# A change to a kernel

A Trainium2 kernel in raw Bass. Each change is traced through the code before it is run; then its result is given, and at the end why.

## The inputs

From the reference program:

~~~python
D_MODEL = 1024
BATCH = 1
SEQ = 256
DEPTH = 1
N_MIXERS = 2
ATT_HEADS = 8
ATT_HEAD_DIM = D_MODEL // ATT_HEADS
MOBA_BLOCK = 256
MOBA_TOPK = 3
MOBA_QUERY_CHUNK = 32
MLSTM_HEADS = 8
MLSTM_DV = D_MODEL // MLSTM_HEADS
MLSTM_DQK = MLSTM_DV // 2
MLSTM_CHUNK = 64
GATE_SOFTCAP = 15.0
D_FF = 4 * D_MODEL
RMS_EPS = 1e-6
N_ATTN_LAYERS = (DEPTH + N_MIXERS - 1) // N_MIXERS
N_MLSTM_LAYERS = DEPTH // N_MIXERS
DEPTH_2 = 2
N_A_LAYERS = DEPTH_2 // 2
N_B_LAYERS = DEPTH_2 - N_A_LAYERS
HGRN_EXPAND = 128
HGRN_HEADS = D_MODEL // HGRN_EXPAND
HGRN_DK = HGRN_EXPAND
HGRN_DV = D_MODEL // HGRN_HEADS
HGRN_D_KEY = HGRN_HEADS * HGRN_DK
HGRN_D_VAL = HGRN_HEADS * HGRN_DV
HGRN_CHUNK = 64
NSA_HEADS = 16
NSA_KV_HEADS = 4
NSA_GROUP = NSA_HEADS // NSA_KV_HEADS
NSA_HEAD_DIM = D_MODEL // NSA_HEADS
NSA_Q_WIDTH = NSA_HEADS * NSA_HEAD_DIM
N_BRANCH = 3
CMP_BLOCK = 32
CMP_STRIDE = 16
CMP_HIDDEN = 256
SEL_BLOCK = 64
N_SELECT = 16
WINDOW = 512
Q_BLOCK = 128
ROPE_THETA = 10000.0
def setup_inputs(seed=0):
    out = dict(first_inputs(seed))
    for name, value in second_inputs(seed + 1).items():
        if name != "x":
            out[name + "_2"] = value
    return out
def setup_inputs(seed=0):
    import zlib
    import numpy as np
    out = dict(_drawn_inputs(seed))
    spreads = {}
    factors = {'ada_b_2': 3.36,
     'norm_mix_2': 8.0,
     'norm_ffn_2': 8.0,
     'hgrn_out_norm_2': 8.0,
     'kv_ada_b_2': 8.0,
     'kv_norm_2': 28.311,
     'nsa_k_norm_2': 28.271,
     'cmp_pos_2': 34.426,
     'nsa_q_norm_2': 28.24}
    for name, (base, spread) in spreads.items():
        noise = np.random.default_rng([zlib.crc32(name.encode()), seed]).standard_normal(out[name].shape)
        drawn = base * np.exp(spread * noise) if base else spread * noise
        out[name] = __import__('jax').numpy.asarray(drawn.astype(out[name].dtype))
    for name, factor in factors.items():
        out[name] = (out[name] * factor).astype(out[name].dtype)
    return out
~~~

## The kernel

This version passes the check below. Parts that the changes do not touch are left out, as marked.

~~~python
from contextlib import ExitStack
import numpy as np
import concourse.bass as bass
from concourse import mybir
F32 = mybir.dt.float32
F32R = mybir.dt.float32r
BF16 = mybir.dt.bfloat16
ALU = mybir.AluOpType
ACT = mybir.ActivationFunctionType
AX = mybir.AxisListType.X
P = 128
T = 256
TT = T // P
D = 1024
KD = D // P
# ... lines 16 to 21 left out
NH, NKV, NG, DN = 16, 4, 4, 64
FFN = -(-8 * D // (3 * 256)) * 256
CB, CS = 32, 16
NCMP = T // CS - CB // CS + 1
CHID = 256
# ... lines 27 to 29 left out
Q_QKV = 0
Q_WO = Q_QKV + N_QKV
Q_FF1 = Q_WO + N_ACC
Q_HIN = Q_FF1 + N_FF1
Q_HOUT = Q_HIN + N_HIN
Q_F2A = Q_HOUT + N_ACC
Q_KV = Q_F2A + N_FF2
Q_NQ = Q_KV + N_KV
Q_CMP = Q_NQ + N_Q
Q_NOUT = Q_CMP + 1
Q_F2B = Q_NOUT + N_ACC
Q_END = Q_F2B + N_FF2
G_HIN = 2 * N_QKV
G_KV = G_HIN + 2 * N_HIN
G_Q = G_KV + 2 * N_KV
G_END = G_Q + 2 * N_Q
# ... lines 46 to 49 left out
M_L0, M_L1, M_L2, M_KV, M_L3, M_END = 0, 6, 12, 18, 22, 28
LCOL = {0: 4 * M_L0, 1: 4 * M_L1, 2: 4 * M_L2, "kv": 4 * M_KV, 3: 4 * M_L3}
VR = {"mix_pre": 0, "ffn_pre": 8, "mix2": 16, "ffn2": 32, "kvn": 48, "c": 56, "pos": 64}
def constants():
    t = np.arange(P)
    ident = np.eye(P, dtype=np.float32)
# ... lines 56 to 82 left out
    bm = (t[:, None] // 16 == np.arange(8)[None, :]).astype(np.float32)
# ... lines 84 to 96 left out
def build(nc, a, out):
    with ExitStack() as ctx:
        def sb(name, shape, dt=F32):
            return ctx.enter_context(nc.sbuf_tensor(name, shape, dt))
        def sem(name):
            return ctx.enter_context(nc.semaphore(name))
        raw = sb("raw", [P, 4, 2048])
# ... lines 104 to 117 left out
        gs = sb("gs", [P, KD])
# ... lines 119 to 124 left out
        mhalf = stat[:, 4:36]
# ... lines 126 to 131 left out
        psum = ctx.enter_context(nc.psum_tensor("psum", [P, 8, 512], F32))
        def cst(name):
            lo, hi_ = SMALL[name]
            return small[:, lo:hi_]
        ident = cst("ident")
        def area(lo, *shape):
            n = int(np.prod(shape))
            v = arena[:, lo:lo + n]
            if len(shape) == 1:
                return v
            names = "abcde"[:len(shape)]
            return v.rearrange(f"p ({' '.join(names)}) -> p {' '.join(names)}", **{k: s for k, s in zip(names, shape)})
# ... lines 144 to 157 left out
        sq = area(1024, 4, T)
# ... lines 159 to 178 left out
        kv = area(0, TT, 6, NKV, DN)
        nq = area(3072, TT, NH, DN)
        nqT = area(5120, 8, T)
        nkT = area(7168, 2, NKV, T)
        nqrT = area(9216, 8, T)
        nt1 = area(11264, 2048)
        kt2 = area(11264, 2, NKV, P)
        fl = area(5120, 2, CB // 2, NCMP, NKV)
        pT2 = area(5120, 2, 384)
# ... lines 188 to 193 stand in the diff
        vbd = area(13872, 2, 8, DN)
        w2s = area(14896, 2, 2, DN)
        wgs = area(15152, KD, 48)
        gat3 = area(15536, TT, 48)
        knb = area(15632, 4, DN)
        nst = area(15888, 192)
# ... lines 200 to 203 left out
        raw_full = [sem(f"raw_full{s}") for s in range(4)]
        hi_ready = [sem(f"hi_ready{s}") for s in range(4)]
        lo_ready = [sem(f"lo_ready{s}") for s in range(4)]
        used = [sem(f"used{s}") for s in range(4)]
        ada_full = [sem(f"ada_full{s}") for s in range(2)]
        ada_used = [sem(f"ada_used{s}") for s in range(2)]
        ada_step, ada_sum, ada_turned, ada_saved = sem("ada_step"), sem("ada_sum"), sem("ada_turned"), sem("ada_saved")
        consts_in, x_in, vec_in = sem("consts_in"), sem("x_in"), sem("vec_in")
        vec_turned, vec_saved, c_ready, ones_set = sem("vec_turned"), sem("vec_saved"), sem("c_ready"), sem("ones_set")
        gain_in, gain_free = sem("gain_in"), sem("gain_free")
        n_sq, n_ms, n_rstd, n_y, n_turned, n_affine, n_hi, n_x = [sem("n_" + s) for s in ("sq", "ms", "rstd", "y", "turned", "affine", "hi", "x")]
        aff_ready = sem("aff_ready")
        p_sq, p_ms, p_rstd, p_res = [sem("p_" + s) for s in ("sq", "ms", "rstd", "res")]
        proj_done, evac_a, evac_d = sem("proj_done"), sem("evac_a"), sem("evac_d")
        acc_done = sem("acc_done")
        up_done, act_done, gate_done, h_turned, h_sq, h_hi, h_lo = [sem(s) for s in ("up_done", "act_done", "gate_done", "h_turned", "h_sq", "h_hi", "h_lo")]
        bg_turned, bg_saved = sem("bg_turned"), sem("bg_saved")
        a_qk, a_qks, a_s, a_m, a_e, a_pt, a_pts, a_o, a_os = [sem("a_" + s) for s in ("qk", "qks", "s", "m", "e", "pt", "pts", "o", "os")]
        t_turned, t_hi, t_x = sem("t_turned"), sem("t_hi"), sem("t_x")
        lev_in, onb_in, dist_in, bias_ready = sem("lev_in"), sem("onb_in"), sem("dist_in"), sem("bias_ready")
        g_a, g_d, g_f = sem("g_a"), sem("g_d"), sem("g_f")
        r_qk, r_qks, r_e, r_ee, r_z, r_k, r_s, r_m, r_am, r_o, r_os = [
# ... lines 226 to 234 stand in the diff
        out_done = sem("out_done")
        def wait(eng, s, v):
            if not isinstance(v, int) or v > 0:
                eng.wait_ge(s, v)
# ... lines 239 to 247 left out
        def _(sp):
            def free_slot(s, n):
                if isinstance(n, int) and n == Q_CMP + 1:
                    sp.wait_ge(used[s], n)
                elif not isinstance(n, int) or n > 0:
                    wait(sp, hi_ready[s], n)
                    wait(sp, lo_ready[s], n)
            def wide(w, s, n, nb, width=512):
                free_slot(s, n)
                v = w.rearrange("(h kt p) n -> h p kt n", h=2, p=P)[s % 2]
                dst = raw[:, s, 0:4 * width].rearrange("p (k n) -> p k n", k=4)
                sp.dma_start(dst, v[:, :, bass.ds(nb * width, width)]).then_inc(raw_full[s], 32)
            def deep(w, s, n, g, kt=2):
                free_slot(s, n)
                v = w.rearrange("(r p) n -> p r n", p=P)
                dst = raw[:, s, 0:kt * D].rearrange("p (k n) -> p k n", k=kt)
                sp.dma_start(dst, v[:, bass.ds(g * kt, kt), :]).then_inc(raw_full[s], 32)
            def gated(w, s, n, fb):
                free_slot(s, n)
                v = w.rearrange("(h kt p) n -> h p kt n", h=2, p=P)[s % 2]
                dst = raw[:, s, :].rearrange("p (k n) -> p k n", k=4)
                sp.dma_start(dst[:, :, 0:256], v[:, :, bass.ds(fb * 256, 256)]).then_inc(raw_full[s], 16)
                sp.dma_start(dst[:, :, 256:512], v[:, :, bass.ds(fb * 256 + FFN, 256)]).then_inc(raw_full[s], 16)
            def ada(w, half, m, nb):
                if not isinstance(m, int) or m > 0:
                    sp.wait_ge(ada_used[half], m)
                v = w.rearrange("(h kt p) n -> h p kt n", h=2, p=P)[half]
                dst = adaw[:, half, :].rearrange("p (k n) -> p k n", k=4)
                sp.dma_start(dst, v[:, :, bass.ds(nb * 512, 512)]).then_inc(ada_full[half], 16)
# ... lines 277 to 341 left out
            for s in range(4):
                wide(a["nsa_w_q_2"][0], s, Q_NQ, s // 2)
                if s < 2:
                    ada(a["ada_w_2"][3], s, M_L3 + 2, 2)
            for s in range(4):
# ... lines 347 to 359 stand in the diff
                mlp2(1, Q_F2B, t)
            mlp2(1, Q_F2B, 10, last=True)
            for i in range(TT):
                sp.wait_ge(p_res, 11 + i)
                sp.dma_start(out[0].rearrange("(i p) d -> p i d", p=P)[:, i, :], res[:, i, :]).then_inc(out_done, 16)
            sp.wait_ge(out_done, 32)
        @block.gpsimd
        def _(pool):
            gp = nc.gpsimd
            chain = Chain(pool, poolc)
# ... lines 370 to 372 left out
            pool.nop().then_inc(ones_set, 1)
            for name, src in (("mix_pre", a["norm_mix_pre"]), ("ffn_pre", a["norm_ffn_pre"]), ("mix2", a["norm_mix_2"]),
                              ("ffn2", a["norm_ffn_2"]), ("c", a["c_2"])):
                r = src.rearrange("l (k p) -> (l k) p", p=P)
                gp.dma_start(vrow1[VR[name]:VR[name] + r.shape[0], :], r).then_inc(vec_in, 16)
            gp.dma_start(vrow1[VR["kvn"]:VR["kvn"] + 8, :], a["kv_norm_2"].rearrange("(k p) -> k p", p=P)).then_inc(vec_in, 16)
            gp.dma_start(vrow1[VR["pos"]:VR["pos"] + 32, :],
                         a["cmp_pos_2"].rearrange("j (a r) d -> (j a) (r d)", r=2)).then_inc(vec_in, 16)
            gp.dma_start(vrow2[0:72, :], a["ada_b_2"][0:3].rearrange("l (k p) -> (l k) p", p=P)).then_inc(vec_in, 16)
            gp.dma_start(vrow2[72:88, :], a["kv_ada_b_2"].rearrange("(k p) -> k p", p=P)).then_inc(vec_in, 16)
            gp.dma_start(vrow2[88:112, :], a["ada_b_2"][3:4].rearrange("l (k p) -> (l k) p", p=P)).then_inc(vec_in, 16)
            gp.dma_start(onb[:], a["hgrn_out_norm_2"][0].partition_broadcast(P)).then_inc(onb_in, 16)
            gp.dma_start(gain_b[:], a["norm_mix_post"][0].partition_broadcast(P)).then_inc(gain_in, 16)
            def rsqrt(src, dst, tmp, n, mean, done):
                chain(gp.tensor_scalar(tmp, src, mean, EPS, ALU.mult, ALU.add))
                gp.tensor_tensor(dst, tmp, n, ALU.pow).then_inc(done, 1)
# ... lines 389 to 397 left out
            gp.dma_start(gain_b[:], a["norm_ffn_post"][0].partition_broadcast(P)).then_inc(gain_in, 16)
# ... lines 399 to 401 left out
            gp.dma_start(lev, a["k_levels"]).then_inc(lev_in, 16)
# ... lines 403 to 405 left out
            for n in range(2 * HH):
# ... lines 407 to 412 left out
                kT = qkTh[h % 2][:, 1, i * P:(i + 1) * P]
                if i == 0:
                    gp.tensor_tensor(ke7[h % 2], ee[0][:, NL, :], kT, ALU.mult)
                gp.tensor_tensor(ke[i][:, 0:NL, :], ee[i][:, 0:NL, :], kT.unsqueeze(1).to_broadcast([P, NL, P]),
                                 ALU.mult).then_inc(r_k, 1)
            pool.wait_ge(r_ms, HH)
            rsqrt(hs[:, 0:16], hs[:, 16:32], hs[:, 32:48], mhalf[:, 0:16], 1.0 / DK, r_rs)
            norm(3)
            norm(4)
# ... lines 422 to 438 stand in the diff
            sc = nc.scalar
            chain = Chain(act, actc)
            def split(s, n, width=2048):
                act.wait_ge(raw_full[s], 32 * n + 32)
                if not isinstance(n, int) or n > 0:
                    act.wait_ge(used[s], n)
                sc.copy(whi[:, s, 0:width], raw[:, s, 0:width]).then_inc(hi_ready[s], 1)
            def norm(k, j, fresh=True):
# ... lines 447 to 453 left out
                else:
                    act.wait_ge(proj_done, G_Q)
                for b in range(4):
                    act.wait_ge(n_affine, 4 * k + b + 1)
                    sc.copy(xhi[:, 2 * b:2 * b + 2, :], xf[:, 2 * b:2 * b + 2, :]).then_inc(n_hi, 1)
# ... lines 459 to 467 left out
            def evac(g, p, dst):
                act.wait_ge(proj_done, g + 1)
                sc.copy(dst, psum[:, 2 * p, 0:dst.shape[-1]]).then_inc(evac_a, 1)
# ... lines 471 to 605 left out
            def mlp2(t, q0, u0, hb, first=False, nxt=2048, last=False):
# ... lines 607 to 609 left out
                for i in range(TT):
                    sc.activation(sil[:, i, :], psum[:, 4 + i, 0:256], ACT.Silu).then_inc(act_done, 1)
# ... lines 612 to 617 left out
                sc.copy(hhi[:, 0:2, :], psum[:, 6, :].rearrange("p (k t) -> p k t", k=2)).then_inc(h_hi, 1)
# ... lines 619 to 626 left out
            for t in range(N_KV):
                for p in range(2):
                    for s in (2 * p, 2 * p + 1):
                        if t == 0:
                            split(s, Q_KV + 1, 1536)
                        elif p == 0:
                            split(s, Q_NQ)
                    evac(G_KV + 2 * t + p, p, kvf[:, 0, (2 * t + p) * 384:(2 * t + p + 1) * 384])
# ... lines 635 to 671 stand in the diff
                        psum[:, 4 + 2 * i:6 + 2 * i, :].rearrange("p b n -> p (b n)")).then_inc(k_["cos"], 1)
            for u in range(2 * NH):
                act.wait_ge(w_m, u + 1)
# ... lines 675 to 691 left out
        def _(v):
            ve = nc.vector
            chain = Chain(v, dve)
            def split(s, n, width=2048):
                v.wait_ge(hi_ready[s], n + 1)
                ve.tensor_tensor(wlo[:, s, 0:width], raw[:, s, 0:width], whi[:, s, 0:width].bitcast(F32),
                                 ALU.subtract).then_inc(lo_ready[s], 1)
            def ada(m, half):
                v.wait_ge(ada_full[half], 16 * m + 16)
                for k in range(4):
                    w = adaw[:, half, k * 512:(k + 1) * 512]
                    c = cact[:, 4 * half + k:4 * half + k + 1]
                    if k:
                        v.wait_ge(ada_step, 6 * m + 3 * half + k)
                    elif half:
                        v.wait_ge(ada_used[0], m + 1)
                    elif not isinstance(m, int) or m > 0:
                        v.wait_ge(ada_turned, m)
                    if half == 0 and k == 0:
                        ins = ve.tensor_scalar(adaacc[:], w, c, None, ALU.mult)
                    else:
                        ins = ve.scalar_tensor_tensor(adaacc[:], w, c, adaacc[:], ALU.mult, ALU.add)
                    ins.then_inc(ada_used[half] if k == 3 else ada_step, 1)
            def ada_save(m, bank=7):
                v.wait_ge(ada_turned, m + 1)
                ve.tensor_copy(adacol[:, bass.ds(m * 4, 4)], psum[:, bank, 0:4]).then_inc(ada_saved, 1)
# ... lines 718 to 733 left out
            def affine(k, j, shift=True):
                for b in range(4):
                    v.wait_ge(n_turned, 4 * j + b + 1)
                    for q in range(2):
                        kt = 2 * b + q
                        src = psum[:, 4 + b, q * T:(q + 1) * T]
# ... lines 740 to 754 left out
            def evac(g, p, dst):
                v.wait_ge(proj_done, g + 1)
                ve.tensor_copy(dst, psum[:, 2 * p + 1, 0:dst.shape[-1]]).then_inc(evac_d, 1)
# ... lines 758 to 769 left out
            def gate_save(k, bank=4):
                v.wait_ge(bg_turned, k + 1)
                ve.tensor_copy(gain_b[:, :], psum[:, bank:bank + 2, :].rearrange("p b n -> p (b n)")).then_inc(bg_saved, 1)
# ... lines 773 to 941 left out
            for t in range(N_KV):
                for p in range(2):
                    for s in (2 * p, 2 * p + 1):
# ... lines 945 to 948 left out
                        if p == 0:
                            ada(M_L3 + 1 + t, s)
                    evac(G_KV + 2 * t + p, p, kvf[:, 1, (2 * t + p) * 384:(2 * t + p + 1) * 384])
                ada_save(M_L3 + 1 + t)
# ... lines 953 to 961 stand in the diff
                    pos = vcol[:, VR["pos"] + 16 * j:VR["pos"] + 16 * j + 16].unsqueeze(2).to_broadcast([P, 16, NKV])
# ... lines 963 to 994 stand in the diff
                ve.tensor_tensor(dst1, x1, cos, ALU.mult)
                chain(ve.tensor_tensor(tmp1, x2, sin, ALU.mult))
                ve.tensor_tensor(dst2, x2, cos, ALU.mult)
# ... lines 998 to 1000 left out
            for i in range(TT):
                for b in range(2):
# ... lines 1003 to 1007 left out
                    sin = rope[:, i, 1, :].unsqueeze(1).to_broadcast([P, NKV, HD])
                    d = nkd[:, i, b, :, 0, :]
                    turn_half(d[:, :, 0:HD], d[:, :, HD:DN], x[:, :, 0:HD], x[:, :, HD:DN], cos, sin,
# ... lines 1011 to 1026 stand in the diff
            v.wait_ge(k_["qn"], 1)
            v.wait_ge(k_["kT"], 1)
            for i in range(TT):
                cos = rope[:, i, 0, :].unsqueeze(1).to_broadcast([P, NH, HD])
                sin = rope[:, i, 1, :].unsqueeze(1).to_broadcast([P, NH, HD])
# ... lines 1032 to 1038 stand in the diff
            ng = nst[:, 128:160].rearrange("p (i h) -> p i h", i=2)
            for i in range(TT):
                x = pc[:, i, :, 0:NCMP]
                for r in range(2):
                    ins = ve.tensor_tensor(pc[:, i, r:NH:2, 0:NCMP],
                                           psum[:, 2 * i + r, 0:128].rearrange("p (h c) -> p h c", c=16)[:, :, 0:NCMP],
                                           cm[:, 0, i, :].unsqueeze(1).to_broadcast([P, NH // 2, NCMP]), ALU.add)
                chain(ins)
# ... lines 1047 to 1052 stand in the diff
                chain(ve.tensor_tensor(x, x, cm[:, 1, i, :].unsqueeze(1).to_broadcast([P, NH, NCMP]), ALU.mult))
                chain(ve.tensor_reduce(ng[:, i, :], x, AX, ALU.add))
            chain(ve.tensor_scalar(ng, ng, 1e-30, None, ALU.max))
            chain(ve.reciprocal(ng, ng))
            v.wait_ge(k_["gs"], 1)
            chain(ve.tensor_tensor(ng, ng, gat3[:, :, 0:NH], ALU.mult))
            for i in range(TT):
# ... lines 1060 to 1065 stand in the diff
                    m = nst[:, 8 * (u % 2):8 * (u % 2) + 8]
                    v.wait_ge(w_s, u + 1)
                    if u >= 2:
                        v.wait_ge(w_e, u - 1)
                    ve.tensor_reduce(m[:, 0:1], psum[:, u % 2, 0:P], AX, ALU.max, negate=True)
                    ve.tensor_reduce(m[:, 1:2], psum[:, u % 2, P:384], AX, ALU.max, negate=True).then_inc(w_m, 1)
                if 1 <= w <= 2 * NH:
# ... lines 1073 to 1076 left out
                    wait(v, w_os, u - 1)
# ... lines 1078 to 1083 left out
                if 2 <= w:
# ... lines 1085 to 1092 left out
                        v.wait_ge(w_os, u)
                    for i in range(TT):
                        ins = ve.scalar_tensor_tensor(ob2[:, i, hq, :], psum[:, 4 + u % 2, i * DN:(i + 1) * DN],
# ... lines 1096 to 1101 stand in the diff
                ada_save(M_L3 + b)
            mods(3, VR["ffn2"] + 8, M_END)
            split(0, Q_F2B)
# ... lines 1105 to 1116 left out
        def _(pe):
            te = nc.tensor
            def mm(dst, lhsT, rhs, start=True, stop=True, open_=False):
                return te.matmul(dst, lhsT, rhs, start=start, stop=stop, skip_group_check=open_)
# ... lines 1121 to 1125 left out
            def norm(j, ada_upto=0, gates=0):
                wait(pe, ada_saved, ada_upto)
# ... lines 1128 to 1145 left out
            def item_ready(s, n):
                pe.wait_ge(lo_ready[s], n + 1)
            def project(n, g, width=512):
                for p in range(2):
                    if not isinstance(g, int) or g >= 2:
                        pe.wait_ge(evac_a, g + p - 1)
                        pe.wait_ge(evac_d, g + p - 1)
                    for half in range(2):
                        s = 2 * p + half
                        item_ready(s, n)
                        for i in range(TT):
                            for k in range(4):
                                kt = 4 * half + k
                                ins = three(psum[:, 2 * p + i, 0:width], xhi[:, kt, i * P:(i + 1) * P], xlo[:, kt, i * P:(i + 1) * P],
                                            s, k * width, width, kt == 0, kt == KD - 1)
# ... lines 1161 to 1167 stand in the diff
                        for f in range(2):
                            for k in range(2):
                                kt = 2 * s + k
# ... lines 1171 to 1176 stand in the diff
                pe.wait_ge(ada_used[1], m + 1)
                for c in range(4):
                    ins = mm(psum[:, bank, c:c + 1], adaacc[:, c * P:(c + 1) * P], ones[:])
                ins.then_inc(ada_turned, 1)
            def gate(key, k, bank=4):
                pe.wait_ge(aff_ready, ("order", 0, 1, 2, "kv", 3).index(key))
                for kt in range(KD):
                    c = LCOL[key] + 16 + kt
                    ins = mm(psum[:, bank + kt // 4, (kt % 4) * P:(kt % 4 + 1) * P], adacol[:, c:c + 1].to_broadcast([P, P]), ident)
                ins.then_inc(bg_turned, 1)
# ... lines 1187 to 1192 left out
            te.transpose(psum[:, 0, 128:240], vrow2[0:112, :], ident[0:112, 0:112]).then_inc(vec_turned, 1)
            pe.wait_ge(ones_set, 1)
            norm(0)
            pe.wait_ge(n_x, 4)
# ... lines 1197 to 1201 left out
            pe.wait_ge(evac_a, G_HIN)
            pe.wait_ge(evac_d, G_HIN)
            for h in range(H1 + 3):
# ... lines 1205 to 1212 left out
                if 1 <= h <= H1:
# ... lines 1214 to 1220 left out
                    mm(psum[:, 2 + g % 2, P:384], x[:, P:T], x[:, T:2 * T], False, True, True).then_inc(a_s, 1)
# ... lines 1222 to 1229 left out
                if 3 <= h:
# ... lines 1231 to 1236 left out
                    mm(o[:, 0:P], pT1[:, g % 2, 0:P], vv[:, 0, :])
                    mm(o[:, P:T], pT1[:, g % 2, P:T], vv[:, 0, :], True, False)
                    mm(o[:, P:T], pT1[:, g % 2, T:384], vv[:, 1, :], False, True).then_inc(a_o, 1)
# ... lines 1240 to 1246 stand in the diff
                for s in range(2):
                    item_ready(s, n)
                    for i in range(TT):
# ... lines 1250 to 1253 left out
                    ins.then_inc(used[s], 1)
                pe.wait_ge(used[1], n + 1)
                pe.nop().then_inc(up_done, 1)
            def down(n, kts, last=False, slots=(2, 3)):
                for s in slots:
# ... lines 1259 to 1265 left out
                    ins.then_inc(used[s], 1)
            def hidden1(t):
                pe.wait_ge(act_done, 2 * t + 2)
                for b in range(2):
                    if b == 1:
                        pe.wait_ge(ada_saved, t + 1)
# ... lines 1272 to 1326 left out
            def scores(n):
# ... lines 1328 to 1333 left out
                if i == 1:
                    wait(pe, r_os, h)
                    mm(psum[:, 7, 0:P], ke7[h % 2], qe[1][:, NL, :])
                mm(psum[:, 6, 384:512], qkTh[h % 2][:, 1, i * P:(i + 1) * P], qkTh[h % 2][:, 0, i * P:(i + 1) * P]).then_inc(r_s, 1)
            def outputs(h):
# ... lines 1339 to 1342 left out
                mm(psum[:, 7, 2 * P:3 * P], x[:, 2, :], hin[:, 2, 0, c], False, True).then_inc(r_o, 1)
# ... lines 1344 to 1355 left out
            pe.wait_ge(r_ee, 2 * HH)
            gate(0, 0, 1)
            outputs(HH - 1)
# ... lines 1359 to 1365 stand in the diff
            pe.wait_ge(n_x, 16)
            def mlp2_hidden(t, gb):
                pe.wait_ge(gate_done, 2 * t + (gb + 2))
# ... lines 1369 to 1372 left out
            def mlp2(q0, u0, hb, gb, m0=None):
# ... lines 1374 to 1378 left out
                with pe.Fori(1, N_FF2) as t:
# ... lines 1380 to 1382 left out
                    if m0 is not None:
                        pe.wait_ge(ada_saved, t + m0)
# ... lines 1385 to 1388 left out
                pe.wait_ge(used[3], q0 + N_FF2)
                pe.nop().then_inc(acc_done, 1)
            mlp2(Q_F2A, U_F2A, HT_F2A, 0, M_L2)
            norm(4, ada_upto=M_L3 + 1)
            pe.wait_ge(n_x, 20)
            for t in range(N_KV):
# ... lines 1395 to 1404 stand in the diff
                        for r in range(2):
# ... lines 1406 to 1436 stand in the diff
            for j in range(2):
                ins = mm(psum[:, 5 + j, 0:DN], selv[0:60, j, :], kcv[0:60, 1, :])
# ... lines 1439 to 1468 stand in the diff
                for hq in range(NH):
                    r = 64 * (hq % 2)
# ... lines 1471 to 1476 stand in the diff
                    ins = te.transpose(psum[:, 2, (2 * i + j) * P:(2 * i + j + 1) * P],
# ... lines 1478 to 1489 stand in the diff
                    hq, b = u // 2, u % 2
                    r = 64 * (hq % 2)
                    if u >= 2:
                        pe.wait_ge(w_e, u - 1)
                    kT = nkT[r:r + 64, b, hq // NG, :]
                    mm(psum[:, u % 2, 0:384], identb[:], causb[:], True, False, True)
                    mm(psum[:, u % 2, 0:P], nqrT[r:r + 64, hq // 2, 0:P], kT[:, 0:P], False, False, True)
                    mm(psum[:, u % 2, P:384], nqrT[r:r + 64, hq // 2, P:T], kT, False, True, True).then_inc(w_s, 1)
# ... lines 1498 to 1505 left out
                if 2 <= w:
# ... lines 1507 to 1515 left out
                    mm(o[:, 0:DN], pT2[:, u % 2, 0:P], vv[:, 0, :])
                    mm(o[:, DN:2 * DN], pT2[:, u % 2, P:T], vv[:, 0, :], True, False)
                    mm(o[:, DN:2 * DN], pT2[:, u % 2, T:384], vv[:, 1, :], False, True).then_inc(w_o, 1)
# ... lines 1519 to 1528 stand in the diff
            norm(5, gates=4)
            pe.wait_ge(n_x, 28)
            mlp2(Q_F2B, U_F2B, HT_F2B, 22)
# ... lines 1532 to 1548 left out
~~~

## The check

Each version is built for the chip and then run in the instruction-level simulator with its race detector on. The run must end, and the outputs must be finite and agree with the reference within bounds. A version can fail by a data race, a semaphore race, a deadlock, NaN or inf, wrong values, a read of memory that it has not written, or a refusal by the build. The simulator fills memory that was never written with NaN and refuses most reads of bytes that still belong to an earlier tile.

## Change 1, to the kernel above

~~~diff
--- before.py
+++ after.py
@@ -188,6 +188,7 @@
         nqr = area(9216, TT, NH, DN)
         nkd = area(9216, TT, 2, NKV, 2, DN)
         hid = area(13312, 2, 2, NCMP * NKV)
+        hidt = area(16080, 2, CHID)
         kcv = area(13552, 2, DN)
         kcd = area(13680, 2, DN)
         kcT = area(13808, NCMP * NKV)
@@ -226,9 +227,9 @@
             sem("r_" + s) for s in ("qk", "qks", "e", "ee", "z", "k", "s", "m", "am", "o", "os")]
         g_hi, g_lo, ml_ready, s_zero = sem("g_hi"), sem("g_lo"), sem("ml_ready"), sem("s_zero")
         r_ms, r_rs, r_n = sem("r_ms"), sem("r_rs"), sem("r_n")
-        nsa_in = sem("nsa_in")
+        nsa_in, knb_in = sem("nsa_in"), sem("knb_in")
         dve, actc, poolc = sem("dve_chain"), sem("act_chain"), sem("pool_chain")
-        k_ = {n: sem("k_" + n) for n in ("even", "evens", "flat", "hid", "hids", "kc", "kcs", "sq", "rs", "kcd", "kct", "kcts",
+        k_ = {n: sem("k_" + n) for n in ("even", "evens", "flat", "hid", "hidst", "hidT", "hids", "kc", "kcs", "sq", "rs", "kcd", "kct", "kcts",
                                          "vb", "vbs", "krope", "kT", "kTs", "g", "gs", "qsq", "qrs", "qn", "qT", "qTs", "qr", "qrT", "qrTs",
                                          "cs", "cm", "ce", "cp", "cT", "cTs", "co", "cos")}
         w_s, w_m, w_e, w_pt, w_pts, w_o, w_os = [sem("w_" + s) for s in ("s", "m", "e", "pt", "pts", "o", "os")]
@@ -347,13 +348,13 @@
                 free_slot(s, Q_CMP)
                 sp.dma_start(raw[:, s, :].rearrange("p (k n) -> p k n", k=8),
                              a["cmp_w1_2"][s // 2].rearrange("(g k p) n -> g p k n", g=2, p=P)[s % 2]).then_inc(raw_full[s], 32)
-            ada(a["ada_w_2"][3], 0, M_L3 + 3, 3)
-            ada(a["ada_w_2"][3], 1, M_L3 + 3, 3)
+            for b in (3, 4):
+                ada(a["ada_w_2"][3], 0, M_L3 + b, b)
+                ada(a["ada_w_2"][3], 1, M_L3 + b, b)
             for s in range(4):
                 deep(a["nsa_w_out_2"][0], s, Q_NOUT, s)
-            for b in (4, 5):
-                ada(a["ada_w_2"][3], 0, M_L3 + b, b)
-                ada(a["ada_w_2"][3], 1, M_L3 + b, b)
+            ada(a["ada_w_2"][3], 0, M_L3 + 5, 5)
+            ada(a["ada_w_2"][3], 1, M_L3 + 5, 5)
             gated(a["ffn_w_in_2"][1], 0, Q_F2B, 0)
             gated(a["ffn_w_in_2"][1], 1, Q_F2B, 0)
             with sp.Fori(0, 10) as t:
@@ -422,17 +423,17 @@
             pool.wait_ge(n_x, 24)
             pool.wait_ge(n_turned, 20)
             with nc.allow_non_contiguous_dma(reason="small operands"):
+                gp.dma_start(knb[:, 0:3, :], a["nsa_k_norm_2"].rearrange("j d -> (j d)").partition_broadcast(P)
+                             .rearrange("p (j d) -> p j d", d=DN)).then_inc(knb_in, 16)
+                gp.dma_start(knb[:, 3, :], a["nsa_q_norm_2"][0].partition_broadcast(P)).then_inc(knb_in, 16)
+                gp.dma_start(wgs, a["nsa_w_q_2"][0].rearrange("(k p) n -> p k n", p=P)[:, :, D:D + 48]).then_inc(nsa_in, 16)
                 gp.dma_start(w2s, a["cmp_w2_2"].rearrange("j (h p) d -> p j h d", p=P)).then_inc(nsa_in, 16)
-                gp.dma_start(wgs, a["nsa_w_q_2"][0].rearrange("(k p) n -> p k n", p=P)[:, :, D:D + 48]).then_inc(nsa_in, 16)
-                gp.dma_start(knb[:, 0:3, :], a["nsa_k_norm_2"].rearrange("j d -> (j d)").partition_broadcast(P)
-                             .rearrange("p (j d) -> p j d", d=DN)).then_inc(nsa_in, 16)
-                gp.dma_start(knb[:, 3, :], a["nsa_q_norm_2"][0].partition_broadcast(P)).then_inc(nsa_in, 16)
             pool.wait_ge(k_["sq"], 1)
             rsqrt(nst[:, 16:32], nst[:, 32:48], nst[:, 48:64], mhalf[:, 0:16], 1.0 / DN, k_["rs"])
             pool.wait_ge(k_["sq"], 2)
+            rsqrt(nst[:, 64:96], nst[:, 96:128], nst[:, 128:160], mhalf[:, 0:32], 1.0 / DN, k_["rs"])
+            pool.wait_ge(k_["sq"], 3)
             rsqrt(nst[0:60, 0:1], nst[0:60, 1:2], nst[0:60, 2:3], mhalf[0:60, 0:1], 1.0 / DN, k_["rs"])
-            pool.wait_ge(k_["sq"], 3)
-            rsqrt(nst[:, 64:96], nst[:, 96:128], nst[:, 128:160], mhalf[:, 0:32], 1.0 / DN, k_["rs"])
             norm(5)
         @block.scalar
         def _(act):
@@ -635,37 +636,41 @@
             norm(5, None, fresh=False)
             for s in (2, 3):
                 split(s, Q_NQ)
+            act.wait_ge(k_["even"], 1)
+            sc.copy(kt2.rearrange("p j h m -> p j (h m)"), psum[:, 5:7, :]).then_inc(k_["evens"], 1)
             nqf = area(3072, TT, D)
             for p in range(2):
                 evac(G_Q + p, p, nqf[:, 0, p * 512:(p + 1) * 512])
-            act.wait_ge(k_["g"], 1)
-            sc.activation(gat3, psum[:, 4, 0:96].rearrange("p (i n) -> p i n", i=2), ACT.Sigmoid).then_inc(k_["gs"], 1)
-            act.wait_ge(k_["even"], 1)
-            sc.copy(kt2.rearrange("p j h m -> p j (h m)"), psum[:, 5:7, :]).then_inc(k_["evens"], 1)
-            act.wait_ge(k_["hid"], 1)
-            sc.activation(hid.rearrange("p j h c -> p (j h c)"), psum[:, 7, 0:240], ACT.Silu).then_inc(k_["hids"], 1)
-            for s in range(4):
-                act.nop().then_inc(hi_ready[s], 1)
-                split(s, Q_NOUT)
             act.wait_ge(evac_d, G_END)
             act.wait_ge(evac_a, G_END)
             act.wait_ge(k_["krope"], 1)
             sc.activation(nt1, nqf.rearrange("p i n -> p (i n)"), ACT.Square).then_inc(k_["qsq"], 1)
+            act.wait_ge(k_["g"], 1)
+            sc.activation(gat3, psum[:, 4, 0:96].rearrange("p (i n) -> p i n", i=2), ACT.Sigmoid).then_inc(k_["gs"], 1)
             act.wait_ge(k_["kT"], 1)
             for b in range(4):
                 sc.copy(nkT.rearrange("p b h t -> p (b h) t")[:, 2 * b:2 * b + 2, :],
                         psum[:, b, :].rearrange("p (k t) -> p k t", k=2)).then_inc(k_["kTs"], 1)
-            for j, (src, dst, b0) in enumerate((("qT", nqT, 0), ("qrT", nqrT, 4))):
+            def turned_save(src, dst, b0):
                 act.wait_ge(k_[src], 1)
                 for b in range(4):
                     sc.copy(dst[:, 2 * b:2 * b + 2, :],
                             psum[:, b0 + b, :].rearrange("p (k t) -> p k t", k=2)).then_inc(k_[src + "s"], 1)
+            act.wait_ge(k_["hid"], 1)
+            sc.activation(hidt[0:60, :, :], psum[0:60, 7, :].rearrange("p (j n) -> p j n", j=2), ACT.Silu).then_inc(k_["hidst"], 1)
+            turned_save("qT", nqT, 0)
+            act.wait_ge(k_["hidT"], 1)
+            sc.copy(hid.rearrange("p j h c -> p (j h c)"), psum[:, 4, 128:368]).then_inc(k_["hids"], 1)
+            for s in range(4):
+                act.nop().then_inc(hi_ready[s], 1)
+                split(s, Q_NOUT)
             act.wait_ge(k_["cm"], 1)
             for i in range(TT):
                 last = sc.activation(pc[:, i, :, 0:NCMP], pc[:, i, :, 0:NCMP], ACT.Exp)
             last.then_inc(k_["ce"], 1)
             act.wait_ge(k_["cT"], 1)
             sc.copy(pcT.rearrange("p j t -> p (j t)"), psum[:, 2, :]).then_inc(k_["cTs"], 1)
+            turned_save("qrT", nqrT, 4)
             act.wait_ge(k_["co"], 1)
             for i in range(TT):
                 sc.copy(ob2[:, i, :, :].rearrange("p h d -> p (h d)"),
@@ -953,9 +958,6 @@
             low(5)
             for s in (2, 3):
                 split(s, Q_NQ)
-            nqf = area(3072, TT, D)
-            for p in range(2):
-                evac(G_Q + p, p, nqf[:, 1, p * 512:(p + 1) * 512])
             v.wait_ge(k_["evens"], 1)
             for j in range(2):
                 for c in range(NCMP):
@@ -963,32 +965,16 @@
                     ins = ve.tensor_tensor(fl[:, j, :, c, :], kt2[:, j, :, 8 * c:8 * c + 16].rearrange("p h a -> p a h"), pos, ALU.add)
             ins.then_inc(k_["flat"], 1)
             v.wait_ge(k_["flat"], 1)
-            v.wait_ge(nsa_in, 64)
             v.wait_ge(evac_a, G_Q)
             v.wait_ge(evac_d, G_Q)
-            kk = kv[:, :, 2:6:2, :, :]
             k2 = nt1[:, 0:1024].rearrange("p (i b h d) -> p i b h d", i=2, b=2, h=4)
             for i in range(TT):
                 for b in range(2):
                     ins = ve.tensor_tensor(k2[:, i, b], kv[:, i, 2 + 2 * b], kv[:, i, 2 + 2 * b], ALU.mult)
             chain(ins)
             ve.tensor_reduce(nst[:, 16:32], nt1[:, 0:1024].rearrange("p (g d) -> p g d", d=DN), AX, ALU.add).then_inc(k_["sq"], 1)
-            v.wait_ge(k_["kc"], 1)
-            ve.tensor_copy(kcv[0:60, :, :], psum[0:60, 4, 256:384].rearrange("p (j d) -> p j d", j=2)).then_inc(k_["kcs"], 1)
-            v.wait_ge(k_["kcs"], 1)
-            chain(ve.tensor_tensor(kcd[0:60, 0, :], kcv[0:60, 0, :], kcv[0:60, 0, :], ALU.mult))
-            ve.tensor_reduce(nst[0:60, 0:1], kcd[0:60, 0, :], AX, ALU.add).then_inc(k_["sq"], 1)
-            v.wait_ge(k_["rs"], 2)
-            for j in range(2):
-                ins = ve.scalar_tensor_tensor(kcd[0:60, j, :], kcv[0:60, 0, :], nst[0:60, 1:2], knb[0:60, 0, :], ALU.mult, ALU.mult)
-            ins.then_inc(k_["kcd"], 1)
-            v.wait_ge(k_["vb"], 1)
-            for j in range(2):
-                ins = ve.tensor_tensor(vbd[:, j, :, :], psum[:, 5 + j, 0:DN].unsqueeze(1).to_broadcast([P, 8, DN]),
-                                       cst("bm").unsqueeze(2).to_broadcast([P, 8, DN]), ALU.mult)
-            ins.then_inc(k_["vbs"], 1)
-            v.wait_ge(k_["kct"], 1)
-            ve.tensor_copy(kcT[:, :], psum[:, 7, 256:316]).then_inc(k_["kcts"], 1)
+            v.wait_ge(k_["rs"], 1)
+            v.wait_ge(knb_in, 32)
             rope = cst("rope").rearrange("p (i j d) -> p i j d", i=2, j=2)
             HD = DN // 2
             def turn_half(dst1, dst2, x1, x2, cos, sin, tmp1):
@@ -1011,16 +997,13 @@
                               nt1[:, 1024:1024 + NKV * HD].rearrange("p (h d) -> p h d", h=NKV))
                     ins = ve.tensor_copy(nkd[:, i, b, :, 1, :], d)
             ins.then_inc(k_["krope"], 1)
-            for s in range(4):
-                v.nop().then_inc(lo_ready[s], 1)
-                split(s, Q_NOUT)
-            ada(M_L3 + 3, 0)
-            ada(M_L3 + 3, 1)
-            ada_save(M_L3 + 3, 4)
+            nqf = area(3072, TT, D)
+            for p in range(2):
+                evac(G_Q + p, p, nqf[:, 1, p * 512:(p + 1) * 512])
+            chain(ve.tensor_scalar(knb[:, 3, :], knb[:, 3, :], DN ** -0.5, None, ALU.mult))
             v.wait_ge(k_["qsq"], 1)
             ve.tensor_reduce(nst[:, 64:96], nt1.rearrange("p (g d) -> p g d", d=DN), AX, ALU.add).then_inc(k_["sq"], 1)
-            chain(ve.tensor_scalar(knb[:, 3, :], knb[:, 3, :], DN ** -0.5, None, ALU.mult))
-            v.wait_ge(k_["rs"], 3)
+            v.wait_ge(k_["rs"], 2)
             qg = nq.rearrange("p i h d -> p (i h) d")
             chain(ve.tensor_tensor(qg, qg, nst[:, 96:128].unsqueeze(2).to_broadcast([P, 2 * NH, DN]), ALU.mult))
             ve.tensor_tensor(qg, qg, knb[:, 3, :].unsqueeze(1).to_broadcast([P, 2 * NH, DN]), ALU.mult).then_inc(k_["qn"], 1)
@@ -1032,7 +1015,22 @@
                 turn_half(nqr[:, i, :, 0:HD], nqr[:, i, :, HD:DN], nq[:, i, :, 0:HD], nq[:, i, :, HD:DN], cos, sin,
                           nt1[:, 512 * i:512 * i + 512].rearrange("p (h d) -> p h d", h=NH))
             v.nop().then_inc(k_["qr"], 1)
-            gate_save(2)
+            v.wait_ge(k_["kc"], 1)
+            ve.tensor_copy(kcv[0:60, :, :], psum[0:60, 7, 0:128].rearrange("p (j d) -> p j d", j=2)).then_inc(k_["kcs"], 1)
+            v.wait_ge(k_["kcs"], 1)
+            chain(ve.tensor_tensor(kcd[0:60, 0, :], kcv[0:60, 0, :], kcv[0:60, 0, :], ALU.mult))
+            ve.tensor_reduce(nst[0:60, 0:1], kcd[0:60, 0, :], AX, ALU.add).then_inc(k_["sq"], 1)
+            v.wait_ge(k_["vb"], 1)
+            for j in range(2):
+                ins = ve.tensor_tensor(vbd[:, j, :, :], psum[:, 5 + j, 0:DN].unsqueeze(1).to_broadcast([P, 8, DN]),
+                                       cst("bm").unsqueeze(2).to_broadcast([P, 8, DN]), ALU.mult)
+            ins.then_inc(k_["vbs"], 1)
+            v.wait_ge(k_["rs"], 3)
+            for j in range(2):
+                ins = ve.scalar_tensor_tensor(kcd[0:60, j, :], kcv[0:60, 0, :], nst[0:60, 1:2], knb[0:60, 0, :], ALU.mult, ALU.mult)
+            ins.then_inc(k_["kcd"], 1)
+            v.wait_ge(k_["kct"], 1)
+            ve.tensor_copy(kcT[:, :], psum[:, 7, 256:316]).then_inc(k_["kcts"], 1)
             cm = cst("cmask").rearrange("p (j i c) -> p j i c", j=2, i=2)
             v.wait_ge(k_["cs"], 1)
             chain(ve.memset(pc, 0.0))
@@ -1047,6 +1045,10 @@
                 chain(ve.tensor_reduce(ng[:, i, :], x, AX, ALU.max))
                 ins = ve.tensor_tensor(x, x, ng[:, i, :].unsqueeze(2).to_broadcast([P, NH, NCMP]), ALU.subtract)
             ins.then_inc(k_["cm"], 1)
+            gate_save(2)
+            for s in (0, 1):
+                v.nop().then_inc(lo_ready[s], 1)
+                split(s, Q_NOUT)
             v.wait_ge(k_["ce"], 1)
             for i in range(TT):
                 x = pc[:, i, :, 0:NCMP]
@@ -1060,6 +1062,9 @@
                 x = pc[:, i, :, 0:NCMP]
                 ins = ve.tensor_tensor(x, x, ng[:, i, :].unsqueeze(2).to_broadcast([P, NH, NCMP]), ALU.mult)
             ins.then_inc(k_["cp"], 1)
+            ada(M_L3 + 3, 0)
+            ada(M_L3 + 3, 1)
+            ada_save(M_L3 + 3, 3)
             for w in range(2 * NH + 2):
                 if w < 2 * NH:
                     u = w
@@ -1096,6 +1101,9 @@
                                                       m[:, 4 + i:5 + i], ob2[:, i, hq, :], ALU.mult, ALU.add)
                     ins.then_inc(w_os, 1)
             turn(2)
+            for s in (2, 3):
+                v.nop().then_inc(lo_ready[s], 1)
+                split(s, Q_NOUT)
             for b in (4, 5):
                 ada(M_L3 + b, 0)
                 ada(M_L3 + b, 1)
@@ -1161,7 +1169,7 @@
                         ins.then_inc(used[s], 1)
                     pe.wait_ge(used[2 * p + 1], n + 1)
                     pe.nop().then_inc(proj_done, 1)
-            def accumulate(n, k_acc):
+            def accumulate(n, m=None):
                 for s in range(4):
                     item_ready(s, n)
                     for i in range(TT):
@@ -1171,6 +1179,8 @@
                                 ins = three(psum[:, 2 * i + f, :], xhi[:, kt, i * P:(i + 1) * P], xlo[:, kt, i * P:(i + 1) * P],
                                             s, k * D + f * 512, 512, kt == 0, kt == KD - 1)
                     ins.then_inc(used[s], 1)
+                    if s == 2 and m is not None:
+                        ada(m)
                 pe.wait_ge(used[3], n + 1)
                 pe.nop().then_inc(acc_done, 1)
             def ada(m, bank=7):
@@ -1240,7 +1250,7 @@
             pe.wait_ge(a_os, H1)
             turn(0, ob1)
             pe.wait_ge(t_x, 4)
-            accumulate(Q_WO, 0)
+            accumulate(Q_WO)
             norm(1)
             pe.wait_ge(n_x, 8)
             def up(n, u):
@@ -1359,7 +1369,7 @@
             turn(1, hin[:, 0, :, :], r_n)
             pe.wait_ge(bg_saved, 1)
             pe.wait_ge(t_x, 8)
-            accumulate(Q_HOUT, 2)
+            accumulate(Q_HOUT)
             pe.wait_ge(p_res, 6)
             gate(1, 1)
             norm(3, gates=2)
@@ -1395,10 +1405,9 @@
                 project(Q_KV + t, G_KV + 2 * t, 384)
                 wait(pe, ada_saved, M_L3 + 1 + t)
                 ada(M_L3 + 1 + t)
-            pe.wait_ge(evac_a, G_Q)
-            pe.wait_ge(evac_d, G_Q)
-            pe.wait_ge(n_x, 24)
-            project(Q_NQ, G_Q)
+            pe.wait_ge(evac_a, G_KV + 3)
+            pe.wait_ge(evac_d, G_KV + 3)
+            pe.wait_ge(n_affine, 24)
             for j in range(2):
                 for h in range(NKV):
                     for i in range(TT):
@@ -1406,31 +1415,58 @@
                             ins = mm(psum[64 * r:64 * r + 64, 5 + j, h * P + i * 64:h * P + i * 64 + 64],
                                      kv[:, i, j, h, :], ident[:, r:P:2])
             ins.then_inc(k_["even"], 1)
-            pe.wait_ge(nsa_in, 64)
+            pe.wait_ge(n_x, 24)
+            project(Q_NQ, G_Q)
+            pe.wait_ge(nsa_in, 32)
             for i in range(TT):
                 for k in range(KD):
                     for x in (xhi, xlo):
                         ins = mm(psum[:, 4, 48 * i:48 * i + 48], x[:, k, i * P:(i + 1) * P].bitcast(F32), wgs[:, k, :],
                                  k == 0 and x is xhi, k == KD - 1 and x is xlo)
             ins.then_inc(k_["g"], 1)
+            def compress(j):
+                for k in range(16):
+                    w1 = raw[:, 2 * j + k // 8, :].rearrange("p (k n) -> p k n", k=8)[:, k % 8, :]
+                    ins = mm(psum[0:60, 7, j * CHID:(j + 1) * CHID], fl[:, j, k, :, :].rearrange("p c h -> p (c h)"), w1, k == 0, k == 15)
+                    if k % 8 == 7:
+                        ins.then_inc(used[2 * j + k // 8], 1)
             pe.wait_ge(k_["flat"], 1)
             for s in range(4):
                 pe.wait_ge(raw_full[s], 32 * Q_CMP + 32)
-            for j in range(2):
-                for hh in range(2):
-                    for k in range(16):
-                        w1 = raw[:, 2 * j + k // 8, :].rearrange("p (k n) -> p k n", k=8)[:, k % 8, hh * P:(hh + 1) * P]
-                        ins = mm(psum[:, 7, (2 * j + hh) * 60:(2 * j + hh + 1) * 60], w1,
-                                 fl[:, j, k, :, :].rearrange("p c h -> p (c h)"), k == 0, k == 15)
-                        if hh == 1 and k % 8 == 7:
-                            ins.then_inc(used[2 * j + k // 8], 1)
+            compress(0)
+            pe.wait_ge(evac_a, G_END)
+            pe.wait_ge(evac_d, G_END)
+            pe.wait_ge(k_["krope"], 1)
+            for b in range(2):
+                for h in range(NKV):
+                    for i in range(TT):
+                        x = b * NKV + h
+                        ins = te.transpose(psum[:, x // 2, (x % 2) * T + i * P:(x % 2) * T + (i + 1) * P],
+                                           nkd[:, i, b, h, :, :].rearrange("p r d -> p (r d)"), ident)
+            ins.then_inc(k_["kT"], 1)
+            compress(1)
             pe.wait_ge(used[3], Q_CMP + 1)
             pe.nop().then_inc(k_["hid"], 1)
-            pe.wait_ge(k_["hids"], 1)
+            def queries(src, x, b0, dst):
+                pe.wait_ge(k_[src], 1)
+                for a2 in range(8):
+                    for i in range(TT):
+                        ins = te.transpose(psum[:, b0 + a2 // 2, (a2 % 2) * T + i * P:(a2 % 2) * T + (i + 1) * P],
+                                           x[:, i, 2 * a2:2 * a2 + 2, :].rearrange("p h d -> p (h d)"), ident)
+                ins.then_inc(k_[dst], 1)
+            pe.wait_ge(k_["kTs"], 4)
+            queries("qn", nq, 0, "qT")
+            pe.wait_ge(k_["hidst"], 1)
             pe.wait_ge(k_["gs"], 1)
             for j in range(2):
                 for hh in range(2):
-                    ins = mm(psum[0:60, 4, 256 + 64 * j:320 + 64 * j], hid[:, j, hh, :], w2s[:, j, hh, :], hh == 0, hh == 1)
+                    x = 2 * j + hh
+                    ins = te.transpose(psum[:, 4, 128 + x * 60:188 + x * 60], hidt[0:60, j, hh * P:(hh + 1) * P], ident[0:60, 0:60])
+            ins.then_inc(k_["hidT"], 1)
+            pe.wait_ge(k_["hids"], 1)
+            for j in range(2):
+                for hh in range(2):
+                    ins = mm(psum[0:60, 7, 64 * j:64 * j + 64], hid[:, j, hh, :], w2s[:, j, hh, :], hh == 0, hh == 1)
             ins.then_inc(k_["kc"], 1)
             pe.wait_ge(k_["kcs"], 1)
             selv = cst("selv").rearrange("p (h m) -> p h m", h=2)
@@ -1439,30 +1475,6 @@
             ins.then_inc(k_["vb"], 1)
             pe.wait_ge(k_["kcd"], 1)
             te.transpose(psum[:, 7, 256:316], kcd[0:60, :, :].rearrange("p j d -> p (j d)"), ident[0:60, 0:60]).then_inc(k_["kct"], 1)
-            ada(M_L3 + 3, 4)
-            pe.wait_ge(k_["krope"], 1)
-            for b in range(2):
-                for h in range(NKV):
-                    for i in range(TT):
-                        x = b * NKV + h
-                        ins = te.transpose(psum[:, x // 2, (x % 2) * T + i * P:(x % 2) * T + (i + 1) * P],
-                                           nkd[:, i, b, h, :, :].rearrange("p r d -> p (r d)"), ident)
-            ins.then_inc(k_["kT"], 1)
-            for j, (src, x, b0) in enumerate((("qn", nq, 0), ("qr", nqr, 4))):
-                pe.wait_ge(k_[src], 1)
-                if j == 0:
-                    pe.wait_ge(k_["kTs"], 4)
-                else:
-                    pe.wait_ge(k_["kcts"], 1)
-                    pe.wait_ge(k_["vbs"], 1)
-                    pe.wait_ge(ada_saved, M_L3 + 4)
-                for a2 in range(8):
-                    for i in range(TT):
-                        ins = te.transpose(psum[:, b0 + a2 // 2, (a2 % 2) * T + i * P:(a2 % 2) * T + (i + 1) * P],
-                                           x[:, i, 2 * a2:2 * a2 + 2, :].rearrange("p h d -> p (h d)"), ident)
-                ins.then_inc(k_["qT" if j == 0 else "qrT"], 1)
-            pe.wait_ge(k_["qrTs"], 4)
-            gate(2, 2)
             pe.wait_ge(k_["qTs"], 4)
             pe.wait_ge(k_["kcts"], 1)
             for i in range(TT):
@@ -1471,6 +1483,11 @@
                     ins = mm(psum[:, 2 * i + hq % 2, hq // 2 * 16:hq // 2 * 16 + NCMP], nqT[r:r + 64, hq // 2, i * P:(i + 1) * P],
                              kcT[r:r + 64, :].rearrange("p (c h) -> p h c", h=NKV)[:, hq // NG, :])
             ins.then_inc(k_["cs"], 1)
+            pe.wait_ge(k_["vbs"], 1)
+            gate(2, 2)
+            pe.wait_ge(bg_saved, 3)
+            pe.wait_ge(ada_saved, M_L3 + 3)
+            queries("qr", nqr, 4, "qrT")
             pe.wait_ge(k_["cp"], 1)
             for i in range(TT):
                 for j in range(2):
@@ -1478,12 +1495,13 @@
                                        pc[:, i, 8 * j:8 * j + 8, :].rearrange("p h c -> p (h c)"), ident)
             ins.then_inc(k_["cT"], 1)
             pe.wait_ge(k_["cTs"], 1)
-            pe.wait_ge(k_["vbs"], 1)
-            pe.wait_ge(bg_saved, 3)
+            pe.wait_ge(k_["qrTs"], 4)
             for i in range(TT):
                 for j in range(2):
                     ins = mm(psum[:, 4 + 2 * i + j, :], pcT[:, 2 * i + j, :], vbd[:, j, :, :].rearrange("p h d -> p (h d)"))
             ins.then_inc(k_["co"], 1)
+            ada(M_L3 + 3, 3)
+            pe.wait_ge(ada_saved, M_L3 + 4)
             for w in range(2 * NH + 2):
                 if w < 2 * NH:
                     u = w
@@ -1519,10 +1537,9 @@
             pe.wait_ge(w_os, 2 * NH)
             turn(2, ob2.rearrange("p i h d -> p i (h d)"))
             pe.wait_ge(t_x, 12)
-            accumulate(Q_NOUT, 4)
-            for b in (4, 5):
-                wait(pe, ada_saved, M_L3 + b)
-                ada(M_L3 + b)
+            accumulate(Q_NOUT, M_L3 + 4)
+            pe.wait_ge(ada_saved, M_L3 + 5)
+            ada(M_L3 + 5)
             pe.wait_ge(p_res, 10)
             pe.wait_ge(ada_saved, M_END)
             gate(3, 3)
~~~

### Trace

1. The hunks in order:
   - Areas: `hidt = area(16080, 2, CHID)` takes columns 16080 to 16591.
   - Semaphores: `knb_in`, `k_["hidst"]` and `k_["hidT"]` are new.
   - SP: the `ada` loads for b = 3 and 4 now both come before the four `deep` loads of Q_NOUT. The load for b = 5 comes after.
   - Pool: the small DMAs are reordered (knb on `knb_in`, wgs and w2s on `nsa_in`), and the second and third rsqrt swap.
   - ACT: `evens` comes earlier, silu goes to `hidt`, `hid` is copied from bank 4, the Q_NOUT splits come after `hids`, and the qrT save comes after `cTs`.
   - DVE: the G_Q evacuation moves behind `krope`, and the kc/vb/kct block behind `qr`. `gate_save(2)` and splits 0 and 1 follow `cm`, `ada(M_L3+3)` follows `cp`, and splits 2 and 3 follow `turn(2)`.
   - PE: `accumulate(n, m)` can run an ada inside. `even` precedes the Q projection. `compress` writes bank 7 with 60 rows. Transposes of `hidt` go to bank 4. The gate, query and ada order changes.

2. `hidt` ends at column 16592, and `nst` ends at 16080, so the two do not overlap. The arena's declared width and lines 200 to 203 are left out, so the bound cannot be formed here.

3. Is `even` too early with `pe.wait_ge(evac_a, G_KV + 3)`? The kv row has 6*4*64 = 1536 columns in groups of 384, so N_KV = 2 and G_Q = G_KV + 4. The count G_KV+3 means that groups 0 to 2 are saved. `kv[:, i, j, h, :]` with j < 2 reads columns 0 to 511, which lie in groups 0 and 1. It writes banks 5 and 6, and `n_affine` >= 24 puts it behind the affine reads. Closed by the group arithmetic.

4. Does the Q projection overwrite unsaved banks? `project` waits for G_Q-1 at p = 0 and G_Q at p = 1 on both evac semaphores. DVE evacuates after `krope`. PE writes `kT` into banks 0 to 3 only after `pe.wait_ge(evac_d, G_END)`. Between them PE writes bank 4 (gates) and bank 7 (`compress(0)`). `compress(0)` needs `k_["flat"]`, which follows DVE's earlier `ada_save` out of bank 7. This closes.

5. Operands of `compress`: lhsT is 128 by 60, rhs is 128 by 256 fp32, and the output is 60 partitions by 256 columns, inside one 2 KiB bank. The start at j = 1 clears the bank's bits, but group 0 is complete and its data stays, as the Trainium skill's PSUM page states. `used` rises at k = 7 and 15 for slots 2j and 2j+1, once each, to Q_CMP+1. Legal.

6. Small DMAs: `pe.wait_ge(nsa_in, 32)` is the full total of wgs plus w2s, and `v.wait_ge(knb_in, 32)` is the full total of the two knb loads. The DMA page says that only the full count means all the data has landed, and both waits are full totals. The rsqrt order 1, q, kc matches DVE's `rs` waits 1, 2, 3 and its `sq` increments.

7. Hidden path: ACT reads bank 7 into `hidt` and raises `hidst`. PE waits for `hidst` and `gs`, then transposes to bank 4, columns 128 to 367. ACT copies them to `hid`, and PE waits for `hids` before writing bank 7, columns 0 to 127. `fl` (5120 to 7039) lies under `nqT`, but ACT writes `nqT` only after `k_["hid"]`, which follows both compress calls. This closes.

8. SP order against the ada consumer. SP runs `ada(..., 0, M_L3 + b, b)` for b = 3, then b = 4, then `deep(..., s, Q_NOUT, s)`. With M_L3 = 22 these are m = 25 and m = 26, and `ada` holds `sp.wait_ge(ada_used[half], m)`. DVE raises `ada_used[half]` once per `ada(m, half)`. The KV loop runs `ada(M_L3 + 1 + t, s)` for t = 0 and 1, so m = 24 is the last and both counts stand at 25. The load for m = 25 passes. The load for m = 26 needs `ada_used[0]` >= 26, so DVE must have finished `ada(25, 0)`.

9. When does DVE reach `ada(M_L3 + 3, 0)`? Its printed place is after the `k_["cp"]` increment. Before it stand `gate_save(2)`, then `for s in (0, 1): v.nop()...; split(s, Q_NOUT)`, then `v.wait_ge(k_["ce"], 1)`. The split waits for `hi_ready[0]` >= Q_NOUT + 1. Q_NOUT is Q_CMP + 1. ACT's splits through Q_NQ leave the count at Q_CMP, its nop makes it Q_NOUT, and only the real `split(0, Q_NOUT)` gives Q_NOUT + 1.

10. Can ACT do that split? It begins with `act.wait_ge(raw_full[s], 32 * n + 32)`, with n = Q_NOUT. The compression load brings slot 0 to 32*Q_CMP + 32 = 32*Q_NOUT. The missing 32 comes only from `deep(..., 0, Q_NOUT, 0)`. On SP that stands behind the m = 26 wait of step 8.

11. The cycle: SP waits at m = 26 for DVE's `ada(25, 0)`. DVE waits in `split(0, Q_NOUT)` for ACT. ACT waits for `raw_full[0]` from SP's `deep`. Could the other side of `free_slot` or a different order break it? `free_slot(0, Q_NOUT)` would pass on `used[0]`, but SP never reaches it. ACT also sits in these splits ahead of `cm` and `ce`, so even without DVE's own splits, `cp` and the ada after it would not come. The earlier order had `deep` before the load for b = 4, so ACT was supplied. The diff removes the earlier DVE `ada(M_L3 + 3, 0)` and shows no replacement ahead of the split.

12. Remaining places, briefly. PE's `gate(2, 2)` writes banks 4 and 5 after `hids` and `vbs`. `queries("qr", ...)` waits for `bg_saved` 3 and comes after the `kcts` wait. `co` waits for `cTs` and `qrTs`. PE would stop at `pe.wait_ge(k_["cp"], 1)`. In the tail, `accumulate(Q_NOUT, M_L3 + 4)` puts ada(26) after slot 2, and DVE's splits 2 and 3 precede that ada. That part has no cycle, but it is not reached.

13. Weighing: steps 3 to 7 found no race or bad value ahead of the stop. The arena width is unseen. The three-engine cycle of step 11 depends on fixed counts and in-order queues, so it holds on every schedule. The forecast is a deadlock among SP, ACT and DVE around the output-weight loads.

Verdict before the run: it deadlocks (chance of passing: 3 in 100).

### Result

The version deadlocked.

~~~text
DeadlockException: Deadlock detected!
simulate(): machine quiescent with 16 timeline(s) still parked — deadlock:
  Core 0: SP waits for DVE, DVE waits for ACT, ACT waits for SP.
  The program has branches, so an instruction said to be still to come may never run.
  Core 0: SP is stuck at I-533 (DMACopy, kernel.py:277): ada_used0 (Sem118) is 25 and must be >= 26. DVE I-2921 (TensorScalarPtr, kernel.py:718) would add 1, but comes 17 instructions after I-2891, where DVE is stuck; 2 more instructions would add to it.
  Core 0: DVE is stuck at I-2891 (TensorTensor, kernel.py:702): hi_ready0 (Sem104) is 32 and must be >= 33. ACT I-1439 (TensorCopy, kernel.py:446) would add 1, but comes 1 instruction after I-1438, where ACT is stuck; 3 more ins
~~~

## Trying a fix

Steps 8 to 11 found this: SP's `ada_used0` 25 of 26 is the m = 26 load, DVE's `hi_ready0` 32 of 33 its `split(0, Q_NOUT)`; the text for ACT is cut. `for b in (3, 4):` set it off. The `deep` loads must precede that load.

~~~diff
--- before.py
+++ after.py
@@ -349,11 +349,11 @@
                 sp.dma_start(raw[:, s, :].rearrange("p (k n) -> p k n", k=8),
                              a["cmp_w1_2"][s // 2].rearrange("(g k p) n -> g p k n", g=2, p=P)[s % 2]).then_inc(raw_full[s], 32)
-            for b in (3, 4):
+            ada(a["ada_w_2"][3], 0, M_L3 + 3, 3)
+            ada(a["ada_w_2"][3], 1, M_L3 + 3, 3)
+            for s in range(4):
+                deep(a["nsa_w_out_2"][0], s, Q_NOUT, s)
+            for b in (4, 5):
                 ada(a["ada_w_2"][3], 0, M_L3 + b, b)
                 ada(a["ada_w_2"][3], 1, M_L3 + b, b)
-            for s in range(4):
-                deep(a["nsa_w_out_2"][0], s, Q_NOUT, s)
-            ada(a["ada_w_2"][3], 0, M_L3 + 5, 5)
-            ada(a["ada_w_2"][3], 1, M_L3 + 5, 5)
             gated(a["ffn_w_in_2"][1], 0, Q_F2B, 0)
             gated(a["ffn_w_in_2"][1], 1, Q_F2B, 0)
~~~

The `deep` loads now need only `used` at Q_NOUT, which the compress calls give, so ACT and DVE pass their splits. DVE then reaches `ada(25, 0)`, whose load is already issued, and that frees the m = 26 load; m = 27 follows `ada(26)` in the tail. No count or space changes. The remaining risk is a fault behind the stop: the late qrT save, bank 3 for ada(25), or ada(26) inside `accumulate`. Their printed waits close. Chance of passing: 88 in 100.

The patched version passed the check.

The pass confirms that issuing the `deep` loads before m = 26 removes the deadlock; it was not run on a chip. It cures the fault with no added wait, giving up only the early issue of the b = 4 load. "The `deep` loads must precede that load" is too strong: by the printed waits, DVE's two `ada(M_L3 + 3, ...)` calls ahead of `split(s, Q_NOUT)` would also free it. No run tested the other hunks one by one.

## Why change 1 failed

The deciding rule comes from the code's waits and is borne out by both runs: on an in-order queue, a load that waits for a buffer holds back every load queued after it, so the increment that frees the buffer must not depend on one of those. Before the change DVE's ada for m = 25 already stood behind the Q_NOUT splits; what protected it was the place of the `deep` loads, ahead of the b = 4 load.

The waits are real semaphore waits that nothing can satisfy, and the Trainium skill's debugging-hangs page lists an unsatisfiable set of waits as a cause of hangs, so a chip would hang too (not run).

The trace in hindsight. The forecast was right, by the real cause, and steps 8 to 11 decided it.

The last sentence of step 11 misleads: the `ada(M_L3 + 3, 0)` that the diff removes from DVE also stood after the Q_NOUT splits, so its move did not make the cycle. Step 2 left the arena bound open because its width is not printed; the build got past it, since the simulator ran. Step 12 says of the tail "That part has no cycle"; the failing run never reaches it, but the patched version keeps the late ada calls and the b = 5 load ahead of the `gated` loads, and its pass bears the step out. The same pass shows no race or wrong value in the parts that steps 3 to 7 and 12 examined, as far as the check goes.

To carry over. When loads on one in-order queue or their consumers are reordered, check for each load that the increment freeing its buffer does not sit behind a consumer of a load queued later.
